# A change to a kernel

A Trainium2 kernel in raw Bass. Each change is traced through the code before it is run; then its result is given, and at the end why.

## The inputs

From the reference program:

~~~python
D_MODEL = 1024
BATCH = 1
SEQ = 256
DEPTH = 2
N_META = 16
CHUNK = 128
D_MIX = D_MODEL
RET_HEADS = 4
RET_DK = 128
RET_DV = 128
RET_WIDTH = RET_HEADS * RET_DV
RET_THETA = 10000.0
DIFF_HEADS = 4
DIFF_D = 64
DIFF_DV = 2 * DIFF_D
DIFF_WIDTH = DIFF_HEADS * DIFF_DV
ROPE_THETA = 500000.0
ROPE_DIMS = DIFF_D // 4
D_FF = 2816
EPS = 1e-6
IN_SIZES = (
    RET_HEADS * RET_DK,
    RET_HEADS * RET_DK,
    RET_WIDTH,
    RET_WIDTH,
    DIFF_HEADS * 2 * DIFF_D,
    DIFF_HEADS * 2 * DIFF_D,
    DIFF_WIDTH,
)
D_IN = sum(IN_SIZES)
N_MIXERS = 2
N_CONV_LAYERS = (DEPTH + 1) // 2
N_ATTN_LAYERS = DEPTH // 2
CONV_WIDTH = 3
HEAD_DIM = 64
N_HEADS = D_MODEL // HEAD_DIM
DILATION_GROUPS = ((128, 1), (512, 4), (2048, 16))
N_GROUPS = len(DILATION_GROUPS)
BLOCK = 128
N_BUCKETS = 32
MAX_EXACT = N_BUCKETS // 2
MAX_DISTANCE = 2048
RMS_EPS = 1e-6
NEG_INF = -1e30
_drawn_inputs = setup_inputs
def setup_inputs(seed=0):
    out = dict(first_inputs(seed))
    for name, value in second_inputs(seed + 1).items():
        if name != "x":
            out[name + "_2"] = value
    return out
def setup_inputs(seed=0):
    import zlib
    import numpy as np
    out = dict(_drawn_inputs(seed))
    spreads = {}
    factors = {'attn_q_gain_2': 8.0, 'attn_k_gain_2': 8.0, 'norm_ffn2_2': 2.711}
    for name, (base, spread) in spreads.items():
        noise = np.random.default_rng([zlib.crc32(name.encode()), seed]).standard_normal(out[name].shape)
        drawn = base * np.exp(spread * noise) if base else spread * noise
        out[name] = __import__('jax').numpy.asarray(drawn.astype(out[name].dtype))
    for name, factor in factors.items():
        out[name] = (out[name] * factor).astype(out[name].dtype)
    return out
~~~

## The kernel

This version passes the check below. Parts that the changes do not touch are left out, as marked.

~~~python
import collections
import itertools
import math
from contextlib import ExitStack
import numpy as np
import concourse.bass as bass
from concourse import mybir
F32 = mybir.dt.float32
F32R = mybir.dt.float32r
ACT = mybir.ActivationFunctionType
ALU = mybir.AluOpType
P = 128
D = 1024
KC = D // P
# ... lines 15 to 21 left out
NRAW = 4
# ... lines 23 to 28 left out
PAIR = 256
TILES = [(0, META), (META, META + P), (META + P, T)]
NDEC = T + T - P + META
NFIRST = 6
# ... lines 33 to 146 left out
def dil_steps(places):
    found = collections.defaultdict(list)
    for b in range(KC):
        own = {**places, **{k: v for k, v in ((DIL_FIRST if b == 0 else DIL_LAST if b == KC - 1 else {}).items()) if k in places}}
        for what in DIL_ORDER:
            for n, (tile, place) in enumerate(own.get(what, ())):
                found[NT * b + tile, place].append((what, (b, n) if what[0] in "QN" else 2 * b + n))
# ... lines 154 to 156 left out
        self.stage, self.first, self.n, self.nk, self.banks = stage, first, n, nk, banks
# ... lines 158 to 160 left out
class Plan:
    def __init__(self, A):
        self.units, self.order = [], []
# ... lines 164 to 168 left out
        for s, (what, c0, _) in enumerate(STAGES):
            self.tile0.append(len(self.summed))
            if what == FFN:
                f = ffns.index(s)
                l, half = f // 2 % 2, f % 2 + 1
                if f < 4:
                    self.weights_ffn((A[f"ffn{half}_w_gate"][l], 0), (A[f"ffn{half}_w_up"][l], 0), A[f"ffn{half}_w_down"][l])
                else:
                    w = A[f"ffn{half}_w_in_2"][l]
                    self.weights_ffn((w, 0), (w, F), A[f"ffn{half}_w_out_2"][l])
                n = 4 if s else NFIRST
                for n in [n] + [1] * (2 * FCH - n):
                    self.run(s, n, KC, c0, range(8))
                for m in range(0, KC, 2):
                    self.run(s, 2, FCH, c0, range(8), m)
            elif what == MIX:
                l = mixers.index(s)
                units = {}
                for kind, i in MIX_TILES:
                    if (kind, i // 2) not in units:
                        units[kind, i // 2] = self.unit(A["w_in"][l], 0, 8, MIX_COLS[kind] + PAIR * (i // 2))
                    self.order.append((units[kind, i // 2], i % 2))
                self.weights_cols(A["w_out"][l], [PAIR * i for i in range(4)])
                firsts = [c0 if kind in ("dq", "rq", "rg") else 0 for kind, _ in MIX_TILES]
                for k in (0, 2):
                    self.run(s, 2, KC, firsts[k:k + 2], range(4))
                for k in range(4, 28):
                    self.run(s, 1, KC, firsts[k], range(4) if k < 12 else range(2), k if k < 12 else k - 12)
                m = 0
                for n in (4, 1, 1, 1, 1):
                    self.run(s, n, KC, c0, (0, 1, 4, 5, 2, 3, 6, 7), m)
                    m += n
            elif what == CONV:
                w = A["conv_w_in_2"][0]
                for i in range(4):
                    self.weights_pair(w, D + i * PAIR, w, 2 * D + i * PAIR)
                    self.weights_cols(w, [i * PAIR])
                self.weights_cols(A["conv_w_out_2"][0], [PAIR * i for i in range(4)])
                for n in [4] + [1] * 20:
                    self.run(s, n, KC, c0, range(8))
                self.out_runs(s, c0)
            else:
                first = len(self.order)
                for b in range(KC):
                    for g, i in DIL_SEQ:
                        self.order.append((self.unit(A["attn_w_qkv_2"][0], 0, 8, (3 * g + i) * D + b * P, P), 0))
                self.weights_cols(A["attn_w_out_2"][0], [PAIR * i for i in range(4)])
                for t in (0, 2):
                    self.run(s, 2, KC, c0, range(4), t)
                for t in range(4, NT * KC):
                    if t % NT < NT - 2:
                        self.run(s, 1, KC, c0, range(3), t - 4)
                    elif t % NT == NT - 2:
                        self.values(s, c0, range(3), t - 4)
                m = 0
                for n in (4, 1, 1, 1, 1):
                    self.run(s, n, KC, c0, range(8), m)
                    m += n
        self.tile0.append(len(self.summed))
        last = {}
        for t, b in enumerate(self.bank):
            self.earlier.append(last.get(b))
            last[b] = t
        self.place, self.prev = [], []
        held = [-NP + i for i in range(NP)]
        for n in range(len(self.order)):
            t = n - first
            mixed = 0 <= t < 9 * KC
            if t == 0:
                since = sorted(range(NP), key=lambda i: held[i])
                kept = max(range(NP - 2), key=lambda i: min(since.index(j) for j in range(i, i + 3)))
            if mixed and t % 9 >= 6:
                place = kept + t % 9 - 6
            else:
                place = min((i for i in range(NP) if not (mixed and kept <= i < kept + 3)), key=lambda i: held[i])
            self.place.append(place)
            self.prev.append(held[place] if held[place] >= 0 else None)
            held[place] = n
        self.through = {}
        for r in itertools.chain(*self.runs):
            for j in range(r.n):
                self.through[r.first + j] = r.piece + (j if r.pieces == r.n else r.pieces * j - 1)
# ... lines 251 to 256 stand in the diff
    def weights_pair(self, wa, ca, wb, cb):
        a, b = self.unit(wa, 0, 8, ca), self.unit(wb, 0, 8, cb)
        self.order += [(a, 0), (b, 0), (a, 1), (b, 1)]
    def weights_cols(self, w, cols):
        for c in cols:
            u = self.unit(w, 0, 8, c)
            self.order += [(u, 0), (u, 1)]
    def weights_ffn(self, gate, up, down):
        cols = range(0, F, PAIR)
        if not self.order:
            each = NFIRST // 2
            firsts = [self.unit(w, 0, 8, first, each * P) for w, first in (gate, up)]
            self.order += [(u, i) for i in range(each) for u in firsts]
            self.order += [(self.unit(w, 0, 8, first + each * P, P), 0) for w, first in (gate, up)]
            cols = range(each * P + P, F, PAIR)
        for c in cols:
            self.weights_pair(gate[0], gate[1] + c, up[0], up[1] + c)
        for i in range(D // PAIR):
            for r, n in ((0, 8), (1024, 8), (2048, 6)):
                u = self.unit(down, r, n, i * PAIR)
                self.order += [(u, 0), (u, 1)]
    def run(self, s, n, nk, c0, banks, turn=None):
        first = len(self.summed)
        turn = first - self.tile0[s] if turn is None else turn
        mm = self.spent[-1] if self.spent else 0
        own = [banks[(turn + j) % len(banks)] for j in range(n)]
        r = Run(s, first, n, nk, c0, own, len(self.spent), mm)
        for i in range(r.rounds):
            self.spent += [mm + i + 1] * n if i < r.rounds - 1 else [mm + i + 1 + j for j in range(n)]
        self.summed += [mm + r.rounds + j for j in range(n)]
        self.bank += own
        self.runs[s].append(r)
    def ahead(self, n):
        last = max(n + 1, 0)
        while last < len(self.order) and (self.prev[last] is None or self.prev[last] <= n):
            last += 1
        return last - 1
    def values(self, s, c0, banks, turn):
        first, mm = len(self.summed), self.spent[-1]
        own = [banks[(turn + j) % len(banks)] for j in range(2)]
        r = Run(s, first, 2, KC, c0, own, len(self.spent), mm)
        r.pieces = 3
        self.spent += [mm + 2] * 3
        self.summed += [mm + 1, mm + 2]
        self.bank += own
        self.runs[s].append(r)
    def out_runs(self, s, c0):
        m = 0
        for n in (3, 1, 1, 1, 1, 1):
            self.run(s, n, KC, c0, range(8), m)
            m += n
class Waits:
    def __init__(self, eng):
        self.eng, self.reached = eng, {}
    def wait_ge(self, sem, value):
        if self.reached.get(sem.name, 0) < value:
            self.eng.wait_ge(sem, value)
            self.reached[sem.name] = value
class Count:
    def __init__(self):
        self.n = 0
    def up(self, by=1):
# ... lines 319 to 325 stand in the diff
    + ["xh", "xl", "sq", "acc", "meand", "sumh", "suml", "sq2", "acc2", "norm", "root", "msr", "root2", "msr2", "rstd"]
    + ["lamw", "smm", "seb", "sexp", "sdone"]
    + ["part", "half", "gated", "silu", "factor", "prod", "ah", "al"]
    + ["shuf", "spun", "qk", "gate", "dsc", "dmax", "dexp", "dp", "turn", "at", "rsc", "rdec",
       "rgate", "zero"]
    + [f"{name}_{kind}" for kind in "dr" for name in ("tm", "vk", "mixv", "hsq", "mean", "hroot", "hms", "hn", "yh", "yl")]
    + ["cv", "cy", "cyh", "cyl"]
    + ["esq", "esh", "esl", "nmm", "nroot", "nms", "nqk", "turned", "rt", "stacked", "hsc", "hmax", "hexp", "hnorm", "htr", "hpt", "hmix", "hyh", "hyl"])
def build(nc, A, out):
    ctx = ExitStack()
    names = [0]
    def alloc(c, shape, dt=F32):
        names[0] += 1
        return c.enter_context(nc.sbuf_tensor(f"t{names[0]}", shape, dt))
    plan = Plan(A)
    T0 = plan.tile0
    with ctx:
        raw = alloc(ctx, [P, NRAW, 8, PAIR])
        whi = alloc(ctx, [P, NP, 8, P], F32R)
        wlo = alloc(ctx, [P, NP, 8, P], F32R)
        h = alloc(ctx, [P, KC, T])
        x = alloc(ctx, [P, KC, 2, T], F32R)
        acc = alloc(ctx, [P, T])
        sq = alloc(ctx, [P, 2, T])
        rs = alloc(ctx, [P, T])
        rstd = alloc(ctx, [P, T])
        vec = alloc(ctx, [P, NVEC])
        square = alloc(ctx, [P, 5, P])
        small = alloc(ctx, [P, 32])
        final = alloc(ctx, [P, 2, KC])
        mean64 = alloc(ctx, [P, P], F32R)
        meand = alloc(ctx, [P, P], F32R)
        total = alloc(ctx, [P, 2, T], F32R)
        IDENT, CENTRE, MEAN, MEAND, MEAN64 = (square[:, i, :] for i in range(5))
        eps = small[:, 0:1]
        lamv = small[:, 4:8].rearrange("p (l m) -> p l m", l=2)
        subw = small[:, 8:10]
        qkg = small[:, 10:16]
        gn = small[:, 24:32]
        block1 = ExitStack()
        with block1:
            rot = alloc(block1, [P, 4, T])
            dec = alloc(block1, [P, 4, NDEC])
            mask = alloc(block1, [P, T])
            region = ExitStack()
            with region:
                a = alloc(region, [P, FCH, 2, T], F32R)
                gs = alloc(region, [P, 2, T])
                sl = alloc(region, [P, 2, T])
                us = alloc(region, [P, 2, T])
                part = alloc(region, [P, 2, SEQ])
                oh = alloc(region, [33, NSEG, P])
                rb = alloc(region, [33, 48])
                eb = alloc(region, [NH, NSEG * P])
                lam = alloc(region, [64, 16])
                ones = alloc(region, [P, P])
            region = ExitStack()
            with region:
                qk = alloc(region, [P, 16, T])
                rotr = alloc(region, [P, 4, T])
                m1 = alloc(region, [P, 2, T])
                sh = alloc(region, [P, 2, T])
                vt = alloc(region, [P, 4, T])
                vk = alloc(region, [P, 3, 3, P])
                sm = alloc(region, [P, 2, T])
                tt = alloc(region, [P, T])
                st = alloc(region, [P, 24])
                lanes = [(alloc(region, [P, NDEC]), alloc(region, [P, T]), alloc(region, [P, T])) for _ in range(2)]
                aT0 = alloc(region, [P, T])
                yv = alloc(region, [P, T])
                y = alloc(region, [P, KC, 2, T], F32R)
            region = ExitStack()
            with region:
                c_cs = alloc(region, [P, 2, SEQ])
                c_us = alloc(region, [P, 2, SEQ])
                c_vp = alloc(region, [P, 2, SEQ + 2])
                c_cv = alloc(region, [P, 4, SEQ])
                c_y = alloc(region, [P, 2, SEQ])
                c_yy = alloc(region, [P, KC, 2, SEQ], F32R)
        region = ExitStack()
        with region:
            d_qk = alloc(region, [P, 2, 3, 2, SEQ])
            d_rt2 = alloc(region, [P, 2])
            d_vk = alloc(region, [P, 2, 2, 3, P])
            d_v12 = alloc(region, [P, 2, 4, P])
            d_sq = alloc(region, [P, 512])
            d_sqh = alloc(region, [P, 2, 512], F32R)
            d_sql = alloc(region, [P, 2, 512], F32R)
            d_rq = alloc(region, [P, 2, 512])
            d_rt = alloc(region, [P, 2, 512])
            d_bias = alloc(region, [P, 2, 2, NKEY])
            d_p = alloc(region, [P, 2, 2, NKEY])
            d_st = alloc(region, [P, 2, 8])
            d_y = alloc(region, [P, KC, 2, SEQ], F32R)
        spare, spare2 = rot, mask
        ps = ctx.enter_context(nc.psum_tensor("ps", [P, 8, 512], F32))
        scr = nc.dram_tensor("bias_rows", [NH, NSEG * P], F32, kind="Internal")
        bands = nc.dram_tensor("bias_bands", [NH, P, 2, NKEY], F32, kind="Internal")
        S = {name: ctx.enter_context(nc.semaphore(f"s_{name}")) for name in SEMS}
        at_pe, at_act, at_dve = (dil_steps(places) for places in (DIL_PE, DIL_ACT, DIL_DVE))
        ffn_of = {s: f for f, s in enumerate(plan.ffns)}
        mix_of = {s: l for l, s in enumerate(plan.mixers)}
        def f32(ap):
            return ap.bitcast(F32)
        def close(t, n, first):
            whole = t[:, :, :, :].rearrange("p k m c -> p (k m c)")
            return whole[:, first:first + n * 2 * SEQ].rearrange("p (k m c) -> p k m c", k=n, m=2)
        x_close, a_close, y_close = close(x, KC, HALF_LINE), close(a, FCH, HALF_LINE), close(y, KC, 0)
        raw_first = raw[:, 0:3, :, :].rearrange("p r k n -> p (r k n)").rearrange(
            "p (k u c) -> p k u c", k=KC, u=2)
        def parts_of(e):
            return x if start_of(e) == 0 else x_close
        def products_of(s):
            return a if STAGES[s][1] == 0 else a_close
        def mixed_of(s):
            return y if STAGES[s][1] == 0 else y_close
        def gain(e, m):
            if e == FINAL:
                return final[:, 0, m:m + 1]
            col = V_FFN1 if e == 0 else STAGES[e - 1][2]
            return vec[:, col + m:col + m + 1]
        def made(e, m):
            if e == 0:
                return S[f"h{m}"], 16
            return S["evac"], T0[e] - KC + m + 1
        def residual(e, m, c0):
            hm = h[:, m, c0:T]
            return by_place(hm) if e < NS and STAGES[e][0] == DIL else hm
        def by_place(ap):
            return ap.rearrange("p (i r) -> p r i", r=4)
        def placed(e, ap):
            return ap.rearrange("p (r i) -> p r i", r=4) if e < NS and STAGES[e][0] == DIL else ap
        def joined(s):
            return STAGES[s][1] == META, FCH * (ffn_of[s] - 3)
        def load_first(eng, k, u):
            wt, _, _, col, n = plan.units[u]
            eng.dma_start(raw_first[:, k, u, :], wt[k * P:k * P + P, col:col + n]).then_inc(S[f"first{k}"], 16)
# ... lines 463 to 469 stand in the diff
            return ap[:, 0:NFIRST, k, :].rearrange("p (s u) n -> p s u n", u=2)
# ... lines 471 to 477 stand in the diff
            return (KC - 2) * (ffn_of[s] - 3)
        def start_of(e):
            return 0 if e == 0 else STAGES[e - 1][1]
        def of_head(name, l, kind, i):
            return S[f"{name}_{kind}"], 4 * l + i + 1
        def groups(l):
            q = TILES if l == 0 else TILES[1:]
            return q[:-1], q[-1:]
        def blocks(l, i, group, n):
            each = 3 if l == 0 else 2
            return 12 * l + each * i + (each - 1) * group + n + 1
        SCORES = {META + P: 0, META: T, 0: T + P + META}
        COL = {0: META + P, META: 0, META + P: 0}
        IN_PARTS = [e for e in range(1, NS) if STAGES[e - 1][0] == FFN and STAGES[e][0] in (FFN, CONV)]
        def norm_bank(n):
            return 3 + n if n < 3 else 3
        block = ctx.enter_context(nc.Block())
        @block.sync
        def _(sp):
            w = Waits(sp)
            load_first(sp, 0, 1)
            sp.dma_start(vec[:, V_FFN1:V_FFN1 + KC], A["vec"][:, V_FFN1:V_FFN1 + KC]).then_inc(S["gains"], 16)
            for k in range(1, KC):
                load_residual(sp, k)
                load_first(sp, k, 0)
                load_first(sp, k, 1)
                if k == 2:
                    sp.dma_start(vec[:, KC:], A["vec"][:, KC:]).then_inc(S["vec"], 16)
            for u, (wt, r0, nk, col, n) in enumerate(plan.units):
# ... lines 507 to 515 stand in the diff
            w.wait_ge(S["out"], 16 * KC)
        @block.gpsimd
        def _(pool):
            w = Waits(pool)
            w.wait_ge(S[f"h{KC - 1}"], 16)
            pool.dma_start(square[:, 3, :], A["c_square"][:, 3, :]).then_inc(S["square"], 16)
            def behind(s, j):
                w.wait_ge(S["mm"], plan.summed[T0[s] + 2 * j + 1])
            behind(0, 1)
            for i in (0, 1, 2, 4):
                pool.dma_start(square[:, i, :], A["c_square"][:, i, :]).then_inc(S["squares"], 16)
            pool.dma_start(oh[:, :, :], A["c_onehot"]).then_inc(S["init"], 16)
            pool.dma_start(rb[0:32, :], A["rel_bias_2"]).then_inc(S["init"], 16)
            pool.dma_start(rb[32:33, :], A["c_ones"][0:1, 0:48]).then_inc(S["init"], 16)
            pool.dma_start(lam[:, 0:8], A["lam"]).then_inc(S["init"], 16)
            pool.dma_start(ones[:, :], A["c_ones"]).then_inc(S["init"], 16)
            for j, (o, name) in enumerate(((rot[:, :, :], "c_rot"), (dec[:, 0:2, :], "c_dec0"),
                                           (dec[:, 2:4, :], "c_dec1"), (mask[:, :], "c_mask"))):
                behind(0, 9 + 2 * j)
                pool.dma_start(o, A[name]).then_inc(S["const"], 16)
            def mixer(s):
                l, cq = mix_of[s], STAGES[s][1]
                def rotate(kind, i, n):
                    c0, q = cq if kind in ("dq", "rq") else 0, 1 if kind in ("dq", "dk") else 0
                    v, row, turned = n % 2, ROW[kind] + i, sh[:, n % 2, 0:T - c0]
                    w.wait_ge(S["shuf"], 16 * l + n + 1)
                    pool.tensor_tensor(turned, turned, rotr[:, 2 * q + 1, c0:T], ALU.mult).then_inc(S["spun"], 1)
                    w.wait_ge(S["spun"], 16 * l + n + 1)
                    w.wait_ge(S["evac"], T0[s] + MIX_TILES.index((kind, i)) + 1)
                    pool.tensor_tensor(qk[:, row, c0:T], m1[:, v, 0:T - c0], turned, ALU.add).then_inc(S["qk"], 1)
                def low_y(kind, i, c):
                    w.wait_ge(*of_head("yh", l, kind, i))
                    hi, lo = (mixed_of(s)[:, c, m, 0:T - cq] for m in range(2))
                    pool.tensor_tensor(lo, yv[:, cq:T] if kind == "d" else qk[:, i, cq:T], f32(hi), ALU.subtract).then_inc(S["yl_" + kind], 1)
                def step(what, i):
                    if what == "O2":
                        low_y("d", i, 4 + i)
                    elif what == "R6":
                        low_y("r", i, i)
                n = 0
                for k, (kind, i) in enumerate(MIX_TILES):
                    if kind in ROW:
                        rotate(kind, i, n)
                        n += 1
                    for what, head in steps_at(k, True) + steps_at(k, False):
                        step(what, head)
                for n in sorted(OUT_STEPS):
                    for what, head in OUT_STEPS[n]:
                        step(what, head)
            def ffn(s):
                f, before = ffn_of[s], joined(s)[1]
                def low_a(j):
                    w.wait_ge(S["ah"], FCH * f + j + 1)
                    pool.tensor_tensor(a_close[:, j, 1, :], us[:, j % 2, 0:SEQ], f32(a_close[:, j, 0, :]),
                                       ALU.subtract).then_inc(S["al"], 1)
                w.wait_ge(S["rstd"], s + 1)
                for j in range(FCH):
                    n = FCH * f + j + 1
                    w.wait_ge(S["silu"], n)
                    pool.tensor_tensor(sl[:, j % 2, 0:SEQ], sl[:, j % 2, 0:SEQ], rstd[:, META:T],
                                       ALU.mult).then_inc(S["factor"], 1)
                    if j:
                        low_a(j - 1)
                low_a(FCH - 1)
            def zeros(s):
                w.wait_ge(S["evac"], T0[s])
                pool.memset(aT0[:, :], 0.0).then_inc(S["zero"], 1)
                pool.memset(tt[:, :], 0.0).then_inc(S["zero"], 1)
            w.wait_ge(S["seb"], 3)
            pool.dma_start(scr.ap(), eb[:, :]).then_inc(S["scr"], 16)
            w.wait_ge(S["scr"], 16)
            zeros(plan.mixers[0])
            mixer(plan.mixers[0])
            for n in range(NH):
                for r in range(2):
                    behind(plan.ffns[1 + n // 8], 1 + 2 * (n % 8) + r)
                    for q in range(2):
                        for c, end, seg in ((0, SEQ, 3 - 2 * q - r), (SEQ, NKEY, 7)):
                            pool.dma_start(bands.ap()[n, 64 * r:64 * r + 64, q, c:end].rearrange("i (k j) -> k i j", j=64),
                                           bass.AP(scr, n * NSEG * P + seg * P + 63, [[P, (end - c) // 64], [-1, 64], [1, 64]])
# ... lines 596 to 607 left out
            def stack_values(b):
                w.wait_ge(S["evac"], T0[s] + NT * b + NT)
                for half in range(2):
                    for g in range(2):
                        pool.dma_start(d_v12[64 * g:64 * g + 64, b % 2, half:4:2, :],
                                       d_vk[64 * half:64 * half + 64, b % 2, :, 1 + g, :]).then_inc(S["stacked"], 16)
# ... lines 614 to 621 left out
        def _(act):
# ... lines 623 to 629 left out
            def highs(upto):
                while hi.n <= min(upto, len(plan.order) - 1):
                    n = hi.n
                    u, half = plan.order[n]
                    nk = plan.units[u][2]
                    w.wait_ge(*loaded(u))
                    if plan.prev[n] is not None:
                        w.wait_ge(S["mm"], plan.spent[plan.prev[n]])
                    act.activation(whi[:, plan.place[n], 0:nk, :], kept(u)[:, 0:nk, half * P:half * P + P],
# ... lines 639 to 691 left out
            def out_chunks(s):
                first = T0[s + 1] - KC
                for r in plan.runs[s]:
# ... lines 695 to 704 left out
                    if halves(s, r):
                        for j in range(r.n):
# ... lines 707 to 709 left out
                            act.activation(part[:, j, :], ps[:, r.banks[j], SEQ:2 * SEQ], ACT.Copy, scale=0.5).then_inc(S["half"], 1)
# ... lines 711 to 919 left out
            for k in range(KC):
# ... lines 921 to 923 left out
                ins = act.activation(first_pieces(whi, k), first_pieces(raw, k), ACT.Copy)
                ins.then_inc(*((S["hi_first"], 1) if k < KC - 1 else (S["hi"], NFIRST)))
            hi.up(NFIRST)
            w.wait_ge(S["vec"], 16)
            w.wait_ge(S["set"], 1)
            for m in range(KC):
                if m == 4:
                    highs(NFIRST)
# ... lines 932 to 937 left out
        def _(dve):
            w = Waits(dve)
            own, lo = Count(), Count()
            def lows(upto):
                while lo.n <= min(upto, len(plan.order) - 1):
                    n = lo.n
                    u, half = plan.order[n]
                    nk = plan.units[u][2]
                    w.wait_ge(S["hi"], n + 1)
                    dve.tensor_tensor(wlo[:, plan.place[n], 0:nk, :], kept(u)[:, 0:nk, half * P:half * P + P],
                                      f32(whi[:, plan.place[n], 0:nk, :]), ALU.subtract).then_inc(S["lo"], 1)
                    lo.up()
            def behind(tile):
                lows(plan.ahead(plan.through[tile] - 1))
            def low_x(e, m):
# ... lines 953 to 957 left out
                hi, lo = (parts_of(e)[:, m, i, 0:T - c0] for i in range(2))
                dve.scalar_tensor_tensor(placed(e, lo), hm, gain(e, m), placed(e, f32(hi)), ALU.mult, ALU.subtract).then_inc(S["xl"], 1)
# ... lines 960 to 1007 left out
            def out_chunks(s, scale):
                first, c0 = T0[s + 1] - KC, STAGES[s][1]
                for r in plan.runs[s]:
# ... lines 1011 to 1014 left out
                    for j in range(r.n):
                        m = r.first - first + j
                        w.wait_ge(S["mm"], plan.summed[r.first + j])
                        if halves(s, r):
                            w.wait_ge(S["half"], half_sums(s) + m + 1)
# ... lines 1020 to 1378 left out
            for k in range(KC):
                low_x(0, k)
                w.wait_ge(*((S["hi_first"], k + 1) if k < KC - 1 else (S["hi"], NFIRST)))
                ins = dve.tensor_tensor(first_pieces(wlo, k), first_pieces(raw, k), f32(first_pieces(whi, k)), ALU.subtract)
                ins.then_inc(*((S["lo_first"], 1) if k < KC - 1 else (S["lo"], NFIRST)))
            lo.up(NFIRST)
# ... lines 1385 to 1390 left out
            for m in range(KC):
                if m == 4:
                    lows(NFIRST)
# ... lines 1394 to 1399 left out
        def _(pe):
            w = Waits(pe)
            def matmuls(r, order, operand, ready, hook=None, each=None, side=None, own=None, both=None):
                turns = [(i, k, j) for i, k in enumerate(order) for j in range(r.n)]
                if side is not None:
                    turns.sort(key=lambda turn: (turn[0] == r.nk - 1, turn[2] == side))
                for n, (i, k, j) in enumerate(turns):
# ... lines 1407 to 1415 left out
                    if i % 8 == 0 and r.piece:
                        w.wait_ge(S["lo"], piece + 1)
# ... lines 1418 to 1421 left out
                    hi, lo = (wt[:, plan.place[piece], k % 8, :] for wt in (whi, wlo))
# ... lines 1423 to 1427 left out
                    ins = pe.matmul(o, lo, xhi, start=False, stop=i == r.nk - 1)
# ... lines 1429 to 1436 left out
            def project_first(r):
# ... lines 1438 to 1446 left out
                for k in range(1, KC):
                    w.wait_ge(S["xl"], k + 1)
                    w.wait_ge(*((S["lo_first"], k + 1) if k < KC - 1 else (S["lo"], NFIRST)))
# ... lines 1450 to 1653 left out
            def dilated(s):
                runs = plan.runs[s]
                def step(what, i):
# ... lines 1657 to 1668 left out
                    elif what == "H1":
# ... lines 1670 to 1676 left out
                        for j in range(2):
                            for half in range(2):
                                place = slice(64 * (2 * j + half), 64 * (2 * j + half) + 64)
                                for m in range(2):
                                    q, k = (d_qk[64 * m:64 * m + 64, b % 2, 0, z, :] for z in range(2))
                                    pe.matmul(ps[64 * half:64 * half + 64, 4 + 2 * m + j, 0:SEQ], q[:, place], k,
                                              start=True, stop=True)
                        for j in range(2):
                            for g in (1, 2):
                                for half in range(2):
                                    c, place = SEQ + 64 * (g - 1), slice(64 * (2 * j + half), 64 * (2 * j + half) + 64)
                                    for m in range(2):
                                        q, k = (d_qk[64 * m:64 * m + 64, b % 2, g, z, place] for z in range(2))
                                        ins = pe.matmul(ps[64 * half:64 * half + 64, 4 + 2 * m + j, c:c + 64], q, k,
# ... lines 1691 to 1716 left out
                def values(r, hook):
                    for j in range(2):
                        o, p0 = ps[:, r.banks[j], 0:3 * P].rearrange("p (g n) -> p g n", g=3), plan.place[r.piece]
                        if j == 0:
                            w.wait_ge(S["lo"], r.piece + 3)
                        w.wait_ge(S["evac"], plan.earlier[r.first + j] + 1)
                        for k in range(KC):
                            hook[j](k)
                            xhi, xlo = (x_close[:, k, m, j * P:(j + 1) * P] for m in range(2))
                            hi, lo = (wt[:, p0:p0 + 3, k, :] for wt in (whi, wlo))
                            pe.matmul(o, xhi, hi, start=k == 0, stop=False)
                            pe.matmul(o, xhi, lo, start=False, stop=False)
# ... lines 1729 to 1769 left out
def kernel(**inputs):
# ... lines 1771 to 1785 left out
    arrays.update(constants())
# ... lines 1787 to 1793 left out
~~~

## The check

Each version is built for the chip and then run in the instruction-level simulator with its race detector on. The run must end, and the outputs must be finite and agree with the reference within bounds. A version can fail by a data race, a semaphore race, a deadlock, NaN or inf, wrong values, a read of memory that it has not written, or a refusal by the build. The simulator fills memory that was never written with NaN and refuses most reads of bytes that still belong to an earlier tile.

## Change 1, to the kernel above

~~~diff
--- before.py
+++ after.py
@@ -251,6 +251,23 @@
         self.last = {}
         for n, (u, _) in enumerate(self.order):
             self.last[u] = n
+        self.rooms()
+    def rooms(self):
+        holder = {(slot, half): NFIRST - 1 for slot in range(NRAW - 1) for half in range(2)}
+        holder.update({(NRAW - 1, half): self.last[2 + half] for half in range(2)})
+        count = [0] * (2 * NRAW)
+        count[NRAW - 1], count[2 * NRAW - 1] = 1, 1
+        self.room = [None] * NRAW
+        for u in range(NRAW, len(self.units)):
+            if self.units[u][4] == P:
+                slot, half = min(holder, key=lambda room: (holder[room], room))
+                mine = [(slot, half)]
+            else:
+                slot, half = min(range(NRAW), key=lambda i: (max(holder[i, 0], holder[i, 1]), i)), 0
+                mine = [(slot, 0), (slot, 1)]
+            count[slot + NRAW * half] += 1
+            self.room.append((slot, half, slot + NRAW * half, 16 * count[slot + NRAW * half], max(holder[m] for m in mine)))
+            holder.update({m: self.last[u] for m in mine})
     def unit(self, w, r0, nk, col, n=PAIR):
         self.units.append((w, r0, nk, col, n))
         return len(self.units) - 1
@@ -319,7 +336,7 @@
         self.n += by
         return self.n
 SEMS = (
-    [f"raw{i}" for i in range(NRAW)] + [f"{name}{i}" for name in ("first", "h") for i in range(KC)]
+    [f"raw{i}" for i in range(2 * NRAW)] + [f"{name}{i}" for name in ("first", "h") for i in range(KC)]
     + ["gains", "vec", "square", "squares", "init", "const", "scr", "bands", "bias0", "bias1", "out"]
     + ["hi", "lo", "warm", "hi_first", "lo_first", "mm", "evac", "set"]
     + ["act", "dve"]
@@ -463,7 +480,9 @@
         def load_residual(eng, k):
             eng.dma_start(h[:, k, :], A["hT"][k * P:k * P + P]).then_inc(S[f"h{k}"], 16)
         def loaded(u):
-            return S[f"raw{u % NRAW}"], 16 * ((u + 2) // NRAW)
+            if u < NRAW:
+                return S[f"raw{NRAW * (u - 2) + NRAW - 1}"], 16
+            return S[f"raw{plan.room[u][2]}"], plan.room[u][3]
         def first_pieces(ap, k):
             if ap is raw:
                 return raw_first[:, k, :, :].rearrange("p u (s n) -> p s u n", n=P)
@@ -471,7 +490,8 @@
         def kept(u):
             if u < NRAW:
                 return raw[:, 3, :, (u - 2) * P:(u - 1) * P]
-            return raw[:, u % NRAW, :, :]
+            slot, half = plan.room[u][0:2]
+            return raw[:, slot, :, half * P:PAIR]
         def halves(s, r):
             return STAGES[s][0] == FFN and joined(s)[0] and r.first + r.n < T0[s + 1]
         def half_sums(s):
@@ -507,9 +527,9 @@
                 if u < 2:
                     continue
                 if u >= NRAW:
-                    w.wait_ge(S["lo"], max(plan.last[u - NRAW] + 1, NFIRST))
+                    w.wait_ge(S["lo"], plan.room[u][4] + 1)
                 sp.dma_start(kept(u)[:, 0:nk, 0:n], wt[r0:r0 + nk * P, col:col + n].rearrange(
-                    "(k p) n -> p k n", p=P)).then_inc(S[f"raw{u % NRAW}"], 16)
+                    "(k p) n -> p k n", p=P)).then_inc(loaded(u)[0], 16)
             for m in range(KC):
                 w.wait_ge(S["evac"], T0[NS] - KC + m + 1)
                 sp.dma_start(out[m * P:(m + 1) * P, :], h[:, m, META:T]).then_inc(S["out"], 16)
~~~

### Trace

1. Hunks in the diff's order.
 - Plan: after `self.last`, `self.rooms()` computes `self.room[u] = (slot, half, sem index, sem value, last order index of the earlier holder)` for units u >= 4.
 - SEMS: `raw0..raw3` becomes `raw0..raw7`.
 - `loaded(u)`: semaphore and value come from `plan.room`; units 2 and 3 use raw3 and raw7.
 - `kept(u)`: slot and half come from `plan.room`; the view is `raw[:, slot, :, half * P:PAIR]`.
 - SP loop: the wait on `lo` uses `plan.room[u][4] + 1`, and the DMA increments `loaded(u)[0]`.

2. Starting state. `weights_ffn` with an empty order makes units 0 and 1 of 384 columns (order 0 to 5), then units 2 and 3 of 128 columns (order 6 and 7). So last[2]=6 and last[3]=7. `raw_first` covers `raw[:, 0:3]`: 3*8*256 = 6144 = 8*2*384 elements, exactly slots 0 to 2. `holder` gives those slots NFIRST-1 = 5, and slot 3's halves 6 and 7. This matches `kept(2) = raw[:, 3, :, 0:128]` and `kept(3) = raw[:, 3, :, 128:256]`. `self.room = [None] * NRAW` and the append from u=4 keep index equal to unit.

3. First trips. u=4 (PAIR) sees slot maxima 5, 5, 5, 7 and takes slot 0, waiting `lo` >= 6. u=5 takes slot 1 with 6, u=6 slot 2 with 6, u=7 slot 3 with 8.
 Is 6 enough for slot 2? Before, u=6 waited for 7. Slot 2 holds only first pieces. Their last DVE read carries `(S["lo"], NFIRST)`, and earlier k run before it on the DVE's strict FIFO. Each waits for its `hi_first` or `hi`, so the ACT reads are done too. 6 frees the slot.
 For u=7, `lo` >= 8 means order 7 is done, the last read of unit 3; unit 2 was order 6.

4. Steady PAIR units. `weights_pair` orders a0 b0 a1 b1, so last[4]=10, last[5]=11; the next pair has 14 and 15. u=8 takes slot 0 with wait 11, u=9 slot 1 with wait 12: the old rule `u - NRAW`. Down columns and `weights_cols` order each unit's halves consecutively, so lasts keep rising and the minimum is always the unit four back.
 MIX_TILES is left out. Could the minimum there be a later unit than the old choice? Evicting the smallest last each time leaves the four largest lasts, so the wait is on the fourth largest. The old code needed last[u-4] to precede unit u's first use, for every u; therefore at most u-3, u-2 and u-1 are still live at that point, and the fourth largest also precedes it. Units are created at first use, so order positions below that need only units already issued by SP. No cycle arises between a load and its release. If lasts rise inside the mixer, the waits equal the old ones.

5. DIL units. `self.unit(..., b * P, P)` makes 72 units with n=P, one order entry each. Let the preceding FFN's last four PAIR units sit in slots A, B, C, D in order of last. Both halves of A tie, so P unit 0 gets A half 0 and unit 1 gets A half 1; 2 and 3 get B, 4 and 5 C, 6 and 7 D. Unit 8 takes A half 0 and waits for unit 0's order. The cycle is eight long, so releases are earlier than the former four back.
 At the end, units 64 to 71 sit two per slot in A, B, C, D, as 72 is a multiple of 8. The output weights need whole slots: `max` gives waits on 65, 67, 69, 71, where the old rule waited on 68, 69, 70, 71. None is later than before, so ACT, blocked in `loaded(u)`, has no new dependency on a later DVE step.

6. Addresses of a half. For half 1, `kept` is `raw[:, slot, :, 128:256]`, width 128. The DMA uses `kept(u)[:, 0:nk, 0:n]` with n=128 and fits. `highs` and `lows` slice `half * P:half * P + P`, where their `half` is the order's half: 0 for every P unit, so 0:128 of the shifted view, exactly what was loaded. Is a half-1 room ever read with order half 1? From unit 4 on, only PAIR units have order half 1, and those get room half 0, a view of 256 columns. For a P unit in half 0, only columns 0:128 are written and read, so the other half's occupant is untouched. Neighbouring halves have disjoint bytes, as units 2 and 3 have in slot 3.

7. Semaphore values. `count[3] = count[7] = 1` agrees with units 2 and 3 each raising raw3 and raw7 by 16. u=7 in slot 3 makes count[3]=2, value 32 on raw3; u=4 makes count[0]=1, value 16 on raw0. A P unit in half 1 of slot i counts on raw{i+4}; raw7's next use is therefore 32.
 Can two DMAs in flight share one semaphore? The Trainium skill's DMA page warns that a count can then be met by the wrong DMA. raw{slot} belongs to half 0 (a PAIR always takes it), and raw{slot+4} to half 1 taken alone. A reuse waits on `lo` past the last order of that half's holder. That `lo` waited `hi`, whose ACT instruction waited `loaded` at the full earlier count. So at most one DMA is outstanding per semaphore. If a PAIR held the slot between two half-1 uses, its own wait took the `max` over both halves, so the chain still holds.
 The `Waits` cache skips a value only if that engine has reached as much on that name; values per name rise, so no new unit's wait is dropped.

8. Overwrite of data still being read. SP's wait of `room[4] + 1` on `lo` means every order up to the holder's last has been subtracted. `lows` has `w.wait_ge(S["hi"], n + 1)` before each subtraction, so both readers, ACT and DVE, are finished. For a PAIR, `last[u]` is the later of its two order entries. SP's wait may be skipped when an earlier, larger value was reached, which is harmless because `lo` only grows.

9. Build matters. Four more semaphores on the list bring it to roughly 130, below the 256 on the core, of which some are reserved. No SBUF is added. `self.last` is complete before `self.rooms()` is called, and every unit appears in `order`, so no key is missing. Starts at column 128 are 512 bytes in, aligned for fp32. `loaded` is defined in `build` before SP's block uses it. Other uses of `raw` in left-out lines cannot be judged; the printed readers all go through `kept` or `first_pieces`.

10. Weighing. No fault follows from the printed lines. The riskiest new access is the DMA of a P unit into one half of a slot whose other half is still being read. The disjoint view in `kept` and the wait `plan.room[u][4] + 1` close it, with the separate raw{slot+4} closing its count. Deadlock is excluded because every holder's last order precedes the new unit's first and no release is later than in the passing version before the change. The forecast is that the version passes.

Verdict before the run: it passes the check (chance of passing: 92 in 100).

### Result

The version passed the check. It also gave the right result on a Trainium2 chip.

## Why change 1 passed

A near version failed with a semaphore race:

~~~text
SemaphoreRace: Activation (I-1826) waits for semaphore $102 s_raw2 >= 16, which can be met by SP (I-76) (incremented it to 16) and also by SP (I-81) (incremented it to 32): on hardware the wait may pass after either.
~~~

From that version to this one:

~~~diff
--- before.py
+++ after.py
@@ -257,5 +257,5 @@
         holder.update({(NRAW - 1, half): self.last[2 + half] for half in range(2)})
         count = [0] * (2 * NRAW)
-        count[2], count[3] = 1, 1
+        count[NRAW - 1], count[2 * NRAW - 1] = 1, 1
         self.room = [None] * NRAW
         for u in range(NRAW, len(self.units)):
@@ -482,5 +482,5 @@
         def loaded(u):
             if u < NRAW:
-                return S[f"raw{u}"], 16
+                return S[f"raw{NRAW * (u - 2) + NRAW - 1}"], 16
             return S[f"raw{plan.room[u][2]}"], plan.room[u][3]
         def first_pieces(ap, k):
~~~

The delicate place is unit 6, the first to reuse slot 2. `rooms` gives that slot's halves `NFIRST - 1` = 5, so SP issues the load at `lo` >= 6, where the old `plan.last[u - NRAW] + 1` gave 7. Order 6, the first use of unit 2, need not have been reached, so unit 6 must not count on unit 2's semaphore.

`S[f"raw{NRAW * (u - 2) + NRAW - 1}"]` puts units 2 and 3 on raw3 and raw7, the semaphores of the halves of slot 3 they occupy, and `count[NRAW - 1], count[2 * NRAW - 1] = 1, 1` matches. The next use of raw3 is unit 7, which waits for `lo` >= 8. DVE reaches 8 only after `hi` 8, and ACT made `hi` 7 only after its wait on raw3 >= 16.

The near version used `S[f"raw{u}"]`, so unit 2 counted on raw2 while unit 6, in slot 2, also did, with value 32. The message names s_raw2 >= 16, met by SP (I-76) and by SP (I-81), likely the loads of units 2 and 6. In the kernel before the change raw2 was shared too, but unit 6 waited for `lo` >= 7, hence for order 6.

The message shows the rule: an increment that a wait did not count but that can also meet it must be ordered after that wait or after the increments that it counted. The Trainium skill's DMA page gives the hardware reason.

The trace in hindsight. The forecast was right. Step 7 decided it: it tied each semaphore to one half of a slot and showed that a reuse waits on `lo` past that half's holder, so the earlier count was already waited for. Step 3 had the figures: unit 6 released at 6 rather than 7, unit 7 at 8.

The listed semaphores recount to 130, and the lasts 6, 7, 10 and 11 hold.

Step 4 argued over the left-out `MIX_TILES`, and step 5 assumed an FFN before the dilated stage without the stage list printed. The simulator pass settles those doubts about deadlock and counts for this schedule; the chip run separately gave the right result.

To carry over. When buffer slots are released by a new rule, check that each load's semaphore belongs to the same room as its release wait, initial loads included. A load released earlier must not count on a semaphore that is waited for at its earlier count alone, unless the load is ordered after that wait or after the increments that the wait counted.
